# A change to a kernel

A Trainium2 kernel in Tile. Each change is traced through the code before it is run; then its result is given, and at the end why.

## The inputs

From the reference program:

~~~python
D_MODEL = 1024
BATCH = 1
SEQ = 1024
DEPTH = 1
GRID_W = 64
CTX_LEN = 256
RET_HEADS = 8
RET_QK_DIM = 64
RET_V_DIM = 128
RET_QK_WIDTH = RET_HEADS * RET_QK_DIM
RET_V_WIDTH = RET_HEADS * RET_V_DIM
CHUNK = 128
ROPE_BASE = 10000.0
FOURIER_GROUPS = 4
FOURIER_GROUP_DIM = 128
FOURIER_WIDTH = FOURIER_GROUPS * FOURIER_GROUP_DIM
Q_OFF = 0
K_OFF = Q_OFF + RET_QK_WIDTH
V_OFF = K_OFF + RET_QK_WIDTH
G_OFF = V_OFF + RET_V_WIDTH
F_OFF = G_OFF + RET_V_WIDTH
IN_COLS = F_OFF + FOURIER_WIDTH
N_BRANCHES = 2
FFN_DIM = 2816
CONV_W = 3
N_MOD = 6
EPS = 1e-6
kernel_name = "hybrid_retention_fourier_convffn_dit_block"
_drawn_inputs = setup_inputs
def setup_inputs(seed: int = 0) -> dict:
    key = jax.random.key(seed)
    ks = jax.random.split(key, 24)
    def nrm(k, shape, scale):
        return jax.random.normal(k, shape, jnp.float32) * scale
    d = D_MODEL
    base_decay = jnp.log(-jnp.log1p(-(2.0 ** (-5.0 - jnp.arange(RET_HEADS, dtype=jnp.float32)))))
    return {
        "x": nrm(ks[0], (BATCH, SEQ, d), 1.0),
        "c": nrm(ks[1], (BATCH, d), 1.0),
        "ctx": nrm(ks[2], (BATCH, CTX_LEN, d), 1.0),
        "c_ctx": nrm(ks[3], (d,), 1.0),
        "w_mod": nrm(ks[4], (DEPTH, d, N_MOD * d), 0.5 * d ** -0.5),
        "b_mod": nrm(ks[5], (DEPTH, N_MOD * d), 0.01),
        "norm1_w": 1.0 + nrm(ks[6], (DEPTH, d), 0.05),
        "w_in": nrm(ks[7], (DEPTH, d, IN_COLS), d ** -0.5),
        "ret_decay_f": base_decay[None] + nrm(ks[8], (DEPTH, RET_HEADS), 0.1),
        "ret_decay_b": base_decay[None] + nrm(ks[9], (DEPTH, RET_HEADS), 0.1),
        "w_ret_out": nrm(ks[10], (DEPTH, RET_V_WIDTH, d), RET_V_WIDTH ** -0.5),
        "w_four_out": nrm(ks[11], (DEPTH, FOURIER_WIDTH, d), FOURIER_WIDTH ** -0.5),
        "w_branch_gate": nrm(ks[12], (DEPTH, d, N_BRANCHES * d), d ** -0.5),
        "b_branch_gate": nrm(ks[13], (DEPTH, N_BRANCHES * d), 0.01),
        "w_out": nrm(ks[14], (DEPTH, d, d), d ** -0.5),
        "norm2_w": 1.0 + nrm(ks[15], (DEPTH, d), 0.05),
        "w_up": nrm(ks[16], (DEPTH, d, 2 * FFN_DIM), d ** -0.5),
        "conv_w": nrm(ks[17], (DEPTH, CONV_W, 2 * FFN_DIM), CONV_W ** -0.5),
        "conv_b": nrm(ks[18], (DEPTH, 2 * FFN_DIM), 0.01),
        "w_down": nrm(ks[19], (DEPTH, FFN_DIM, d), FFN_DIM ** -0.5),
        "final_norm_w": 1.0 + nrm(ks[20], (d,), 0.05),
    }
def setup_inputs(seed=0):
    import zlib
    import numpy as np
    out = dict(_drawn_inputs(seed))
    spreads = {}
    factors = {'b_mod': 4.894, 'norm1_w': 4.289, 'b_branch_gate': 33.104, 'norm2_w': 3.36, 'conv_b': 8.0}
    for name, (base, spread) in spreads.items():
        noise = np.random.default_rng([zlib.crc32(name.encode()), seed]).standard_normal(out[name].shape)
        drawn = base * np.exp(spread * noise) if base else spread * noise
        out[name] = __import__('jax').numpy.asarray(drawn.astype(out[name].dtype))
    for name, factor in factors.items():
        out[name] = (out[name] * factor).astype(out[name].dtype)
    return out
~~~

## The kernel

This version passes the check below.

~~~python
from contextlib import ExitStack
import concourse.bass as bass
import concourse.tile as tile
from concourse import mybir
from concourse.masks import make_identity
from concourse._compat import with_exitstack
F32 = mybir.dt.float32
F32R = mybir.dt.float32r
I32 = mybir.dt.int32
AF = mybir.ActivationFunctionType
ALU = mybir.AluOpType
PSUM = bass.MemoryType.PSUM
DRAM = bass.MemoryType.DRAM
P = 128
D = 1024
L = 1024
LC = 256
KD = D // P
NT = L // P
H = 8
QK = 64
FF = 2816
NF = FF // P
EPS = 1e-6
GRID_W = 64
T4 = 17
WPRI = 0
ONACT = (1, 1, 0)
MODS = (2, 2, 2, 2)
ONPOOL = (3,5)
SPLIT_U = ((1, 0),)
LOG2E = 1.4426950408889634
MAGIC = 12582912.0
LN2_HI = -0.693359375
LN2_LO = 2.12194440e-4
EXP_C = [1.0, 0.5, 1.0 / 6, 1.0 / 24, 1.0 / 120, 1.0 / 720, 1.0 / 5040]
@with_exitstack
def tile_block(ctx: ExitStack, tc: tile.TileContext, a: dict, out: bass.AP):
    nc = tc.nc
    V, S, T, G = nc.vector, nc.scalar, nc.tensor, nc.gpsimd
    dma = nc.sync.dma_start
    def tt(out, in0, in1, op):
        V.tensor_tensor(out=out, in0=in0, in1=in1, op=op)
    def tsc(out, in0, s1, op0, s2=None, op1=None):
        if op1 is None:
            V.tensor_scalar(out=out, in0=in0, scalar1=s1, scalar2=None, op0=op0)
        else:
            V.tensor_scalar(out=out, in0=in0, scalar1=s1, scalar2=s2, op0=op0, op1=op1)
    def stt(out, in0, s, in1, op0, op1):
        V.scalar_tensor_tensor(out=out, in0=in0, scalar=s, in1=in1, op0=op0, op1=op1)
    ADD, SUB, MUL = ALU.add, ALU.subtract, ALU.mult
    const = ctx.enter_context(tc.tile_pool(name="const", bufs=1))
    wp = ctx.enter_context(tc.tile_pool(name="wp", bufs=2))
    ap = ctx.enter_context(tc.tile_pool(name="ap", bufs=4))
    dr = ctx.enter_context(tc.tile_pool(name="dr", bufs=1, space=DRAM))
    ident = const.tile([P, P], F32, name="ident")
    make_identity(nc, ident)
    silrow = const.tile([P, D], F32, name="silrow")
    modc = const.tile([P, 4, KD], F32, name="modc")
    sel = const.tile([P, 2], F32, name="sel")
    bmodc = const.tile([P, 6, KD], F32, name="bmodc")
    norms = const.tile([P, 2, KD], F32, name="norms")
    a1 = const.tile([P, KD, 2], F32, name="a1")
    b1 = const.tile([P, KD, 2], F32, name="b1")
    a2 = const.tile([P, KD], F32, name="a2")
    b2 = modc[:, 2, :]
    bbg = const.tile([P, 16], F32, name="bbg")
    convw = const.tile([P, 2 * NF, 3], F32, name="convw")
    convb = const.tile([P, 2 * NF], F32, name="convb")
    mhalf = const.tile([P, 4], F32, name="mhalf")
    epsc = const.tile([P, 1], F32, name="epsc")
    ycx = silrow[:, :LC]
    ones = const.tile([P, 256], F32, name="ones")
    V.memset(mhalf, -0.5)
    V.memset(epsc, EPS)
    r_d = dr.tile([H, P, L], F32, name="r_d")
    sr_d = dr.tile([KD, P, L], F32, name="sr_d")
    t_d = dr.tile([KD, P, L], F32, name="t_d")
    g_d = [dr.tile([1, L], F32, name=f"g_d{i}") for i in range(2)]
    def split(hi, lo, src):
        S.copy(hi, src)
        tt(lo, src, hi.bitcast(F32), SUB)
    def wload(w, i, name, scale=None, pool=None):
        hi, lo = ((pool or wp).tile([P, 2048], F32R, tag=f"w{n}", name=f"{name}{i}{n}") for n in ("hi", "lo"))
        for s in range(2):
            raw = wp.tile([P, 1024], F32, tag="wraw", bufs=3, name=f"{name}{i}r{s}")
            dma(raw, w[i, s])
            if scale is not None:
                tt(raw, raw, scale, MUL)
            c = slice(s * 1024, s * 1024 + 1024)
            with tc.high_priority(offset=WPRI):
                split(hi[:, c], lo[:, c], raw)
        return hi, lo
    def wload_k(w, i, name, k=KD, scale=None, pool=None):
        return view(wload(w, i, name, scale, pool), "p (k n) -> p k n", k=k)
    def mm3(o, l, r, first, last):
        T.matmul(o, l[0], r[0], start=first, stop=False)
        T.matmul(o, l[0], r[1], start=False, stop=False)
        T.matmul(o, l[1], r[0], start=False, stop=last)
    def view(w, rest, **kw):
        return tuple(t.rearrange(rest, **kw) for t in w)
    def pick(w, *idx):
        return tuple(t[idx] for t in w)
    ALL = slice(None)
    def blk(i, n=P):
        return slice(i * n, i * n + n)
    pr = [ctx.enter_context(tc.tile_pool(name="pr0", bufs=2, space=PSUM))]
    kps = ctx.enter_context(ExitStack())
    kp = kps.enter_context(tc.tile_pool(name="kp", bufs=1, space=PSUM))
    rcount = [0]
    def mmt(name):
        return pm[0].tile([P, 1024], F32, tag="mm", name=name)
    pm = []
    def rt(name):
        rcount[0] += 1
        return pr[rcount[0] % len(pr)].tile([P, 512], F32, tag="r", name=name)
    def mod_cols(pool, sil, w, j):
        ps = rt(f"m1_{j}p")
        for s in range(2):
            raw = pool.tile([P, 1024], F32, tag="mraw", bufs=8, name=f"m1_{j}r{s}")
            dma(raw, w[j, s])
            for q in range(4):
                T.matmul(ps[32 * q:32 * q + 32, :256], sil[:, 4 * s + q, :], raw[:, blk(q, 256)],
                         start=(s == 0), stop=(s == 1), tile_position=(0, 32 * q))
        rows = pool.tile([P, 256], F32, tag="mrows", bufs=2, name=f"m1_{j}rows")
        S.copy(rows, ps[:, :256])
        pc = ps[:, 256:260]
        for b in range(2):
            T.matmul(pc[:, 2 * b:2 * b + 2], rows[:, blk(b)], sel, start=True, stop=True)
        tsc(a1[:, j, :], pc[:, 0:2], bmodc[:, 0, j:j + 1], ADD, 1.0, ADD)
        tsc(a1[:, j, :], a1[:, j, :], norms[:, 0, j:j + 1], MUL)
        tsc(b1[:, j, :], pc[:, 2:4], bmodc[:, 1, j:j + 1], ADD)
    def mod_dot(i):
        raw = wp.tile([P, 1024], F32, tag="wraw", bufs=3, name=f"mt{i}")
        dma(raw, a["wmT"][i])
        q, j = divmod(i, KD)
        acc = const.tile([P, 2], F32, tag="modh", bufs=2, name=f"mh{i}")
        for h in range(2):
            c = blk(h, 512)
            V.scalar_tensor_tensor(out=raw[:, c], in0=raw[:, c], scalar=1.0, in1=silrow[:, c], op0=MUL, op1=MUL,
                                   accum_out=acc[:, h:h + 1])
        stt(modc[:, q, j:j + 1], acc[:, 0:1], acc[:, 1:2], bmodc[:, 2 + q, j:j + 1], ADD, ADD)
        if j == KD - 1:
            if q == 1:
                stt(a2, modc[:, 1, :], 1.0, norms[:, 1, :], ADD, MUL)
            elif q != 2:
                ps = rt(f"gt{q}")
                T.transpose(out=ps[0:KD, 0:P], in_=modc[:, q, :], identity=ident)
                row = const.tile([KD, P], F32, tag="grow", name=f"gr{q}")
                S.copy(row, ps[0:KD, 0:P])
                dma(g_d[q // 3].rearrange("a (k p) -> (a k) p", p=P), row)
    def t2(pool, name, n=512, dt=F32, tag="t2"):
        return pool.tile([P, 512], dt, tag=tag, bufs=T2[tag], name=name)[:, :n]
    def expo(dst, x, pool, n, shift, lim):
        t1, tr, ti = (t2(pool, f"e{c}", n, dt, "t2b") for c, dt in (("k", F32), ("r", F32), ("i", I32)))
        tsc(x, x, -lim, ALU.max, 88.0, ALU.min)
        tsc(t1, x, LOG2E, MUL, MAGIC, ADD)
        tsc(t1, t1, -MAGIC, ADD)
        stt(tr, t1, LN2_HI, x, MUL, ADD)
        stt(tr, t1, LN2_LO, tr, MUL, ADD)
        tsc(ti, t1, 127.0 + shift, ADD)
        V.tensor_single_scalar(ti, ti, 23, op=ALU.logical_shift_left)
        tsc(t1, tr, EXP_C[6], MUL)
        for c in EXP_C[5::-1]:
            stt(t1, t1, c, tr, ADD, MUL)
        stt(dst, t1, 1.0, ti.bitcast(F32), ADD, MUL)
    def rstd_bc(pool, slices, n, name, y=None):
        ps = rt(f"ss{name}")
        for k in range(KD):
            sq = t2(pool, f"sq{name}{k}", n)
            q = 32 * (k % 4)
            S.activation(sq, slices[k], AF.Square)
            T.matmul(ps[q:q + 32, :n], ones[:, 0:32], sq, start=(k < 4), stop=(k >= 4), tile_position=(0, q))
        part = t2(pool, f"pt{name}", n)
        S.copy(part, ps[:, :n])
        T.matmul(ps[:, :n], ones[:, 128:256], part, start=True, stop=True)
        if y is None:
            y = pool.tile([P, 512], F32, tag="tab", bufs=3, name=f"y{name}")[:, :n]
        u, v = (t2(pool, f"{c}{name}", n) for c in "uv")
        S.activation(y, ps[:, :n], AF.Abs_reciprocal_sqrt, bias=epsc, scale=1.0 / D)
        tsc(v, ps[:, :n], 1.0 / D, MUL, EPS, ADD)
        tt(u, y, y, MUL)
        tt(u, u, v, MUL)
        tsc(u, u, -0.5, MUL, 1.5, ADD)
        tt(y, y, u, MUL)
        return y
    def h_slice(src, y, hi, lo, k, col, on_act):
        m, b = a1[:, k, col:col + 1], b1[:, k, col:col + 1]
        if on_act:
            tt(src, src, y, MUL)
            S.activation(src, src, AF.Identity, bias=b, scale=m)
            split(hi, lo, src)
        else:
            stt(src, src, m, y, MUL, MUL)
            S.activation(hi, src, AF.Identity, bias=b)
            stt(lo, src, b, hi.bitcast(F32), ADD, SUB)
    hT = [tuple(ap.tile([P, KD, 512], F32R, tag="A", name=f"h{t}{n}") for n in "hl") for t in range(2)]
    T2 = {"t2": 5}
    with tc.tile_pool(name="sp", bufs=1) as sp:
        xh = [sp.tile([P, KD, 512], F32, name=f"xh{t}") for t in range(2)]
        ccs = sp.tile([P, KD, 2], F32, name="ccs")
        sil = sp.tile([P, KD, 32], F32, name="sil")
        V.memset(sil, 0.0)
        dma(ccs, a["cc"])
        S.activation(sil[:, :, 0:2], ccs, AF.Silu)
        V.memset(ones[:, 0:128], 1.0)
        V.memset(ones[:, 128:256], 1.0 / 32)
        w0 = [None] * KD
        groups = [(0, slice(0, 256), (0, 1)), (0, slice(256, 512), (2, 3)), (1, slice(0, 512), (4, 5))]
        def load_x(g):
            t, c, _ = groups[g]
            for q in ((0, 1), (2, 3), (4, 5, 6, 7))[g]:
                nk = 4 if g < 2 else 2
                dma(xh[t][:, blk(q % (KD // nk), nk), c], a["xT"][q].rearrange("p (k n) -> p k n", k=nk))
        def x_slices(g):
            t, c, _ = groups[g]
            return [xh[t][:, k, c] for k in range(KD)]
        w0t = [tuple(wp.tile([P, 4, 512], F32R, tag=f"w{n}", name=f"w0{i}{n}") for n in ("hi", "lo")) for i in range(2)]
        def load_w0(q):
            raw = wp.tile([P, 1024], F32, tag="wraw", bufs=3, name=f"w0r{q}")
            dma(raw, a["w_qkv0"][q // 2, q % 2])
            raw = raw.rearrange("p (k n) -> p k n", k=2)
            for k in range(2):
                w0[2 * q + k] = pick(w0t[q // 2], ALL, 2 * (q % 2) + k)
            ks = slice(2 * (q % 2), 2 * (q % 2) + 2)
            split(w0t[q // 2][0][:, ks], w0t[q // 2][1][:, ks], raw)
        def k_step(k, n, ps):
            mm3(ps, pick(hT[n // 4], ALL, k, blk(n % 4)), w0[k], k == 0, k == KD - 1)
        def h_step(g, k):
            t, c, _ = groups[g]
            h_slice(xh[t][:, k, c], ys[g], hT[t][0][:, k, c], hT[t][1][:, k, c], k, 0, ONACT[g])
        def k_steps(g, k):
            for n in groups[g][2]:
                k_step(k, n, psk[n])
        def mod(k):
            if k < KD:
                mod_cols(sp, sil, a["wm1"], k)
                if k % 2 == 0:
                    load_w0(k // 2)
        def rms(g):
            c = groups[g][1]
            return rstd_bc(sp, x_slices(g), c.stop - c.start, f"x{g}")
        psk = [kp.tile([P, 512], F32, name=f"pk{n}") for n in range(6)]
        load_x(0)
        for t, n in ((bmodc, "bmodc"), (norms, "norms"), (sel, "sel")):
            dma(t, a[n])
        ys = [rms(0)]
        mod(0)
        h_step(0, 0)
        k_steps(0, 0)
        load_x(1)
        ys.append(rms(1))
        mod(1)
        h_step(1, 0)
        k_steps(1, 0)
        for g in range(2):
            h_step(g, 1)
            k_steps(g, 1)
        load_x(2)
        mod(2)
        ys.append(rms(2))
        h_step(2, 0)
        for g in range(2):
            h_step(g, 2)
            k_steps(g, 2)
        k_steps(2, 0)
        h_step(2, 1)
        mod(3)
        for k in range(1, KD):
            mod(k + 3)
            if k + 2 < KD:
                h_step(0, k + 2)
                h_step(1, k + 2)
            if k + 1 < KD:
                h_step(2, k + 1)
            if k == 4:
                cs = [sp.tile([P, 4, 256], F32, tag="mraw", bufs=8, name=f"cs{i}") for i in range(2)]
                for i in range(2):
                    dma(cs[i], a["ctxT"][:, 4 * i:4 * i + 4, :])
                rstd_bc(sp, [cs[k // 4][:, k % 4, :] for k in range(KD)], LC, "c", ycx)
            if k > 2:
                k_steps(0, k)
                k_steps(1, k)
            k_steps(2, k)
        psk += [rt(f"pk{n}") for n in (6, 7)]
        for k in range(KD):
            for n in (6, 7):
                k_step(k, n, psk[n])
        wg0 = wload_k(a["w_g"], 0, "wg")
    T2 = {"t2": 3, "t2b": 3}
    with tc.tile_pool(name="rp", bufs=1) as rp:
        def t4(name, shape=(4, 256), dt=F32):
            return rp.tile([P, *shape], dt, tag="t4", bufs=T4, name=name)
        ctt = [t4(f"ctt{i}") for i in range(2)]
        hc = [tuple(t4(f"hc{i}{n}", dt=F32R) for n in "hl") for i in range(2)]
        kcs = t4("kcs", (2, 512))
        s0_all = rp.tile([P, H, P], F32, name="s0_all")
        dec = rp.tile([P, 32], F32, name="dec")
        lg = rp.tile([P, 32], F32, name="lg")
        expc = rp.tile([P, 6], F32, name="expc")
        ropec = rp.tile([P, NT, 2, 32], F32, name="ropec")
        decm = rp.tile([P, 4, P], F32, name="decm")
        sm = rp.tile([P, 56], F32, name="sm")
        smx = rp.tile([P, 56], F32, name="smx")
        for t, n in ((ropec, "ropec"), (dec, "dec"), (expc, "expc"), (decm, "decm")):
            dma(t, a[n])
        for i in range(2):
            dma(ctt[i], a["ctxT"][:, 4 * i:4 * i + 4, :])
        def decay_tables(p):
            x = t2(rp, f"dx{p}", tag="t2b")
            tab = rp.tile([P, 4, P], F32, tag="tab", bufs=1, name=f"tab{p}")
            for i in range(2):
                h = 2 * p + i
                tsc(x[:, blk(i)], decm[:, 0, :], lg[:, h:h + 1], MUL)
                stt(x[:, blk(i)], decm[:, 1, :], lg[:, 8 + h:9 + h], x[:, blk(i)], MUL, ADD)
                tsc(x[:, blk(2 + i)], decm[:, 2 + i, :], lg[:, 24 + 2 * p + i:25 + 2 * p + i], MUL)
            expo(tab.rearrange("p a b -> p (a b)"), x, rp, 512, -3, 84.0)
            for i in range(2):
                stt(tab[:, i, :], ident, 0.125, tab[:, i, :], MUL, ADD)
            return tab
        def in_proj(wk, t, ps):
            for n in range(4):
                for k in range(KD):
                    mm3(ps[:, n, :], pick(hT[t], ALL, k, blk(n)), wk(k), k == 0, k == KD - 1)
        def rope(ps, dst, n0, nt, name):
            pv = ps.rearrange("p n (g two d) -> p n g two d", two=2, d=32)
            qv = dst.rearrange("p n (g two d) -> p n g two d", two=2, d=32)
            c = ropec[:, n0:n0 + nt, 0, :].unsqueeze(2).broadcast_to([P, nt, 4, 32])
            s = ropec[:, n0:n0 + nt, 1, :].unsqueeze(2).broadcast_to([P, nt, 4, 32])
            prod = []
            for i in range(2):
                u, w = [t2(rp, f"ro{name}{i}{j}", P * nt, tag="t2b").rearrange("p (n g d) -> p n g d", n=nt, g=4)
                        for j in range(2)]
                tt(u, pv[:, :, :, 0, :], s if i else c, MUL)
                tt(w, pv[:, :, :, 1, :], c if i else s, MUL)
                prod.append((u, w))
            for i in range(2):
                tt(qv[:, :, :, i, :], *prod[i], ADD if i else SUB)
        def ctx_proj(wk, name):
            ps = rt(name).rearrange("p (n c) -> p n c", n=2)
            for n in range(2):
                for k in range(KD):
                    mm3(ps[:, n, :], pick(hc[k // 4], ALL, k % 4, blk(n)), wk(k), k == 0, k == KD - 1)
            return ps
        def ctx_state(p, wk):
            vc = t2(rp, f"vc{p}").rearrange("p (n c) -> p n c", n=2)
            S.copy(vc, ctx_proj(wk, f"vc{p}"))
            kcfb = t2(rp, f"kcfb{p}").rearrange("p (j h f d) -> p j h f d", j=2, h=2, f=2)
            for j in range(2):
                for f in range(2):
                    c = 16 + 16 * j + 8 * f + 2 * p
                    tt(kcfb[:, j, :, f, :], kcs[:, j, blk(p)].rearrange("p (h d) -> p h d", h=2),
                       sm[:, c:c + 2].unsqueeze(2).broadcast_to([P, 2, QK]), MUL)
            ps = rt(f"s0{p}")
            for i in range(2):
                for j in range(2):
                    T.matmul(ps[:, blk(i)], kcfb[:, j, i].rearrange("p a b -> p (a b)"), vc[:, j, blk(i)],
                             start=(j == 0), stop=(j == 1))
            S.copy(s0_all[:, 2 * p:2 * p + 2, :], ps[:, :256].rearrange("p (h e) -> p h e", h=2))
        def retention(p, qkr, vt, tab, sg):
            kfb = [t4(f"kfb{p}{i}", (NT, P)) for i in range(2)]
            qT = t4(f"qT{p}", (L,))
            kT = t4(f"kT{p}", (L,))
            for i in range(2):
                for t in range(2):
                    for f in range(2):
                        S.mul(kfb[i][:, 4 * t:4 * t + 4, blk(f, QK)], qkr[t][:, :, P + QK * i:P + QK * i + QK],
                              sm[:, 8 * f + 2 * p + i:8 * f + 2 * p + i + 1])
            for i, dst in ((1, kT), (0, qT)):
                for t in range(2):
                    ps = rt(f"tr{p}{t}{i}")
                    for n in range(4):
                        T.transpose(out=ps[:, blk(n)], in_=qkr[t][:, n, blk(i)], identity=ident)
                    S.copy(dst[:, blk(t, 512)], ps)
            qfb, ss = [], []
            for i in range(2):
                h = 2 * p + i
                hp = blk(i, QK)
                qfb.append(t4(f"qfb{h}", (L,)))
                ss.append(t4(f"ss{h}", (NT, P)))
                s = ss[i]
                S.copy(s[0:64, 0, :], s0_all[0:64, h, :])
                S.copy(s[64:128, NT - 1, :], s0_all[64:128, h, :])
                kv = [rt(f"kv{h}{t}") for t in range(2)]
                for n in range(NT):
                    T.matmul(kv[n // 4][:, blk(n % 4)], kfb[i][:, n, :], vt[n // 4][:, n % 4, blk(i)],
                             start=True, stop=True)
                for n in range(NT - 1):
                    stt(s[0:64, n + 1, :], s[0:64, n, :], sm[0:64, 48 + h:49 + h],
                        kv[n // 4][0:64, blk(n % 4)], MUL, ADD)
                    m = NT - 1 - n
                    stt(s[64:128, m - 1, :], s[64:128, m, :], sm[64:128, 48 + h:49 + h],
                        kv[m // 4][64:128, blk(m % 4)], MUL, ADD)
                for f in range(2):
                    tt(qfb[i][blk(f, QK), :].rearrange("p (n c) -> p n c", n=NT),
                       qT[hp, :].rearrange("p (n c) -> p n c", n=NT),
                       tab[hp, 2 + f, :].unsqueeze(1).broadcast_to([QK, NT, P]), MUL)
            for i in range(2):
                for t in range(2):
                    h = 2 * p + i
                    hp = blk(i, QK)
                    sc = rt(f"sc{h}{t}")
                    for n in range(4):
                        c = blk(4 * t + n)
                        T.matmul(sc[:, blk(n)], kT[hp, c], qT[hp, c], start=True, stop=True)
                    pt = t2(rp, f"pt{h}{t}").rearrange("p (n c) -> p n c", n=4)
                    tt(pt, sc.rearrange("p (n c) -> p n c", n=4),
                       tab[:, i, :].unsqueeze(1).broadcast_to([P, 4, P]), MUL)
                    o = rt(f"o{h}{t}")
                    for n in range(4):
                        T.matmul(o[:, blk(n)], pt[:, n, :], vt[t][:, n, blk(i)], start=True, stop=False)
                        T.matmul(o[:, blk(n)], qfb[i][:, blk(4 * t + n)], ss[i][:, 4 * t + n, :],
                                 start=False, stop=True)
                    st = rp.tile([P, 4, 6], F32, tag="st", bufs=2, name=f"st{h}{t}")
                    mv = rp.tile([P, 4, 2], F32, tag="mv", bufs=2, name=f"mv{h}{t}")
                    rs = rp.tile([P, 4], F32, tag="rst", bufs=2, name=f"rst{h}{t}")
                    nm = rp.tile([P, 4], F32, tag="nm", bufs=2, name=f"nm{h}{t}")
                    for n in range(4):
                        V.bn_stats(st[:, n, :], o[:, blk(n)])
                        V.bn_aggr(mv[:, n, :], st[:, n, :])
                    tsc(rs, mv[:, :, 1], EPS, ADD)
                    G.tensor_tensor(out=rs, in0=rs, in1=mhalf, op=ALU.pow)
                    stt(nm, mv[:, :, 0], -1.0, rs, MUL, MUL)
                    on = t2(rp, f"on{h}{t}").rearrange("p (n c) -> p n c", n=4)
                    for n in range(4):
                        S.activation(on[:, n, :], o[:, blk(n)], AF.Identity, bias=nm[:, n:n + 1],
                                     scale=rs[:, n:n + 1])
                    ot = rt(f"ot{h}{t}")
                    for n in range(4):
                        T.transpose(out=ot[:, blk(n)], in_=on[:, n, :], identity=ident)
                    ro = t2(rp, f"rr{h}{t}")
                    tt(ro, ot, sg[i][:, blk(t, 512)], MUL)
                    dma(r_d[h][:, blk(t, 512)], ro)
        def gate_proj(p, w):
            sg = []
            for i in range(2):
                ps = mmt(f"g{p}{i}")
                for t in range(2):
                    for k in range(KD):
                        mm3(ps[:, blk(t, 512)], pick(w, ALL, k, blk(i)), pick(hT[t], ALL, k), k == 0, k == KD - 1)
                sg.append(t4(f"sg{p}{i}", (L,)))
                S.activation(sg[i], ps, AF.Silu)
            return sg
        def qkv_tiles(p):
            return [t4(f"qkr{p}{t}") for t in range(2)], [t4(f"v{p}{t}") for t in range(2)]
        qkr, vt = qkv_tiles(0)
        for n in range(NT):
            ps = psk[n].rearrange("p (n c) -> p n c", n=1)
            t, c = n // 4, slice(n % 4, n % 4 + 1)
            S.copy(qkr[t][:, c, :], ps[:, :, 0:256])
            S.copy(vt[t][:, c, :], ps[:, :, 256:512])
            if n % 4 == 3:
                rope(qkr[t], qkr[t], 4 * t, 4, f"0{t}")
        kps.close()
        pm.append(ctx.enter_context(tc.tile_pool(name="pm", bufs=2, space=PSUM)))
        pr.append(ctx.enter_context(tc.tile_pool(name="pr1", bufs=2, space=PSUM)))
        cs = [ctt[k // 4][:, k % 4, :] for k in range(KD)]
        for k in range(KD):
            h_slice(cs[k], ycx, hc[k // 4][0][:, k % 4, :], hc[k // 4][1][:, k % 4, :], k, 1, True)
        expo(lg, dec, rp, 32, 0, 87.0)
        tsc(lg, lg, -1.0, MUL)
        for f in range(2):
            tsc(smx[:, blk(f, 8)], lg[:, blk(f, 8)], expc[:, f:f + 1], MUL)
            for i in range(2):
                tsc(smx[:, 16 + 16 * i + 8 * f:24 + 16 * i + 8 * f], lg[:, blk(f, 8)],
                    expc[:, 2 + 2 * i + f:3 + 2 * i + f], MUL)
        tsc(smx[:, 48:56], lg[:, 16:24], float(P), MUL)
        expo(sm, smx, rp, 56, 0, 87.0)
        tab = decay_tables(0)
        sg = gate_proj(0, wg0)
        for i in range(2):
            w = wload_k(a["w_kc"], i, "wkc")
            S.copy(kcs[:, :, blk(i, 256)], ctx_proj(lambda k: pick(w, ALL, k), f"kc{i}"))
        for p in range(4):
            w = wload_k(a["w_v"], p, "wvc")
            ctx_state(p, lambda k: pick(w, ALL, k))
        dma(silrow, a["crow"].partition_broadcast(P))
        S.activation(silrow, silrow, AF.Silu)
        mods = list(range(4 * KD))
        def run_mods(n):
            for _ in range(min(n, len(mods))):
                mod_dot(mods.pop(0))
        retention(0, qkr, vt, tab, sg)
        for p in range(1, 4):
            qkr, vt = qkv_tiles(p)
            w = wload_k(a["w_qk"], p - 1, "wqk")
            for t in range(2):
                ps = mmt(f"qk{p}{t}").rearrange("p (n c) -> p n c", n=4)
                in_proj(lambda k: pick(w, ALL, k), t, ps)
                S.copy(qkr[t], ps)
                rope(qkr[t], qkr[t], 4 * t, 4, f"{p}{t}")
            w = wload_k(a["w_v"], p, "wv")
            for t in range(2):
                ps = mmt(f"v{p}{t}").rearrange("p (n c) -> p n c", n=4)
                in_proj(lambda k: pick(w, ALL, k), t, ps)
                S.copy(vt[t], ps)
            tab = decay_tables(p)
            run_mods(MODS[0])
            sg = gate_proj(p, wload_k(a["w_g"], p, "wg"))
            run_mods(MODS[1])
            retention(p, qkr, vt, tab, sg)
        for t, n in ((bbg, "bbg"), (convw, "convw"), (convb, "convb")):
            dma(t, a[n])
        def gate(w, js, cs, ss, name):
            pss = [mmt(f"{name}{c}") for c in cs]
            for t in range(2):
                for j, ps in zip(js, pss):
                    for k in range(KD):
                        mm3(ps[:, blk(t, 512)], pick(w, ALL, k, blk(j)), pick(hT[t], ALL, k), k == 0, k == KD - 1)
            for c, ps, s in zip(cs, pss, ss):
                S.activation(s, ps, AF.Sigmoid, bias=bbg[:, c:c + 1])
        for i in range(4):
            w = wload_k(a["w_bg"], i, "wbr")
            for j in range(2):
                s = t4(f"sr{2 * i + j}", (L,))
                gate(w, (j,), (2 * i + j,), (s,), "gr")
                dma(sr_d[2 * i + j], s)
                run_mods(MODS[2])
    with tc.tile_pool(name="zp", bufs=1) as zp, tc.tile_pool(name="fp", bufs=1) as fp:
        z = tuple(zp.tile([P, 4, L], F32R, name=f"z{n}") for n in "hl")
        fourc = zp.tile([P, 2304], F32, name="fourc")
        cdft = zp.tile([P, 256], F32, name="cdft")
        dma(fourc, a["fourc"])
        dma(cdft, a["cdft"])
        def fourier(g, ps):
            f = fp.tile([P, L], F32, tag="f", name=f"f{g}")
            S.copy(f, ps)
            eo = fp.tile([P, L], F32, tag="eo", name=f"eo{g}")
            e, o = eo[:, :512], eo[:, 512:]
            tt(e, f[:, :512], f[:, 512:], ADD)
            tt(o, f[:, :512], f[:, 512:], SUB)
            F = fp.tile([P, L], F32, tag="F", name=f"F{g}")
            for op, c in ((SUB, 1), (ADD, 256)):
                tt(F[:, c:c + 255], o[:, 1:256], o[:, 511:256:-1], op)
            S.copy(F[:, 0:1], o[:, 0:1])
            S.copy(F[:, 511:512], o[:, 256:257])
            tt(F[:, 768:1024], e[:, 0:256], e[:, 256:512], ADD)
            d = f[:, 0:256]
            tt(d, e[:, 0:256], e[:, 256:512], SUB)
            for op, c in ((SUB, 513), (ADD, 640)):
                tt(F[:, c:c + 127], d[:, 1:128], d[:, 255:128:-1], op)
            S.copy(F[:, 512:513], d[:, 0:1])
            S.copy(F[:, 767:768], d[:, 128:129])
            X = fp.tile([P, 10, P], F32, tag="X", name=f"X{g}")
            C, SN = cdft[:, 0:128], cdft[:, 128:256]
            for lo, blocks in ((0, [(0, C), (1, C), (2, SN), (3, SN)]), (4, [(4, C), (5, SN)]),
                               (6, [(6, cdft), (7, cdft)])):
                pc = rt(f"X{g}{lo}")
                c = 0
                for b, m in blocks:
                    n = m.shape[1]
                    T.matmul(pc[:, c:c + n], F[:, blk(b)], m, start=True, stop=True)
                    c += n
                V.tensor_copy(X[:, lo:lo + c // P, :], pc[:, :c].rearrange("p (b n) -> p b n", n=P))
            po, pe = rt(f"zo{g}"), rt(f"ze{g}")
            for i in range(2):
                T.matmul(po[:, 0:256], X[:, i, :], fourc[:, blk(i, 256)], start=(i == 0), stop=(i == 1))
            for i in range(2):
                T.matmul(po[:, 256:512], X[:, 2 + i, :], fourc[:, blk(2 + i, 256)], start=(i == 0), stop=(i == 1))
            T.matmul(pe[:, 0:128], X[:, 4, :], fourc[:, 1024:1152], start=True, stop=True)
            T.matmul(pe[:, 128:256], X[:, 5, :], fourc[:, 1152:1280], start=True, stop=True)
            for i in range(4):
                T.matmul(pe[:, 256:512], X[:, 6 + i, :], fourc[:, 1280 + 256 * i:1536 + 256 * i],
                         start=(i == 0), stop=(i == 3))
            q = fp.tile([P, 384], F32, tag="q", bufs=1, name=f"q{g}")
            S.copy(q[:, 0:256], po[:, 256:512])
            S.copy(q[:, 256:384], pe[:, 128:256])
            zf = fp.tile([P, L], F32, tag="zf", bufs=1, name=f"zf{g}")
            tt(zf[:, 1:512:2], po[:, 0:256], q[:, 0:256], SUB)
            tt(zf[:, 1023:512:-2], po[:, 0:256], q[:, 0:256], ADD)
            tt(zf[:, 2:511:4], pe[:, 0:128], q[:, 256:384], SUB)
            tt(zf[:, 1022:513:-4], pe[:, 0:128], q[:, 256:384], ADD)
            S.copy(zf[:, 0:1024:4], pe[:, 256:512])
            split(z[0][:, g, :], z[1][:, g, :], zf)
        for i in range(2):
            w = wload_k(a["w_f"], i, "wf")
            for j in range(2):
                ps = mmt(f"f{i}{j}")
                for t in range(2):
                    for k in range(KD):
                        mm3(ps[:, blk(t, 512)], pick(w, ALL, k, blk(j)), pick(hT[t], ALL, k), k == 0, k == KD - 1)
                fourier(2 * i + j, ps)
        wfo = None
        for i in range(4):
            w = wload_k(a["w_bg"], 4 + i, "wbf")
            if i % 2 == 0:
                wfo = wload_k(a["w_four"], i // 2, "wfo", 4, pool=zp)
            ss = [fp.tile([P, L], F32, tag="s", bufs=2, name=f"s{2 * i + j}") for j in range(2)]
            if i == 3:
                gate(w, (0, 1), (14, 15), ss, "gf")
            for j in range(2):
                m = 2 * i + j
                if i < 3:
                    gate(w, (j,), (8 + m,), (ss[j],), "gf")
                ps = mmt(f"fo{m}")
                for t in range(2):
                    for k in range(4):
                        mm3(ps[:, blk(t, 512)], pick(wfo, ALL, k, blk(m % 4)), pick(z, ALL, k, blk(t, 512)),
                            k == 0, k == 3)
                tt(ss[j], ss[j], ps, MUL)
                dma(t_d[m], ss[j])
                run_mods(MODS[3])
    def load_r(t):
        r = tuple(ap.tile([P, KD, 512], F32R, tag="A", name=f"r{t}{n}") for n in "hl")
        for q in range(4):
            raw = wp.tile([P, 1024], F32, tag="wraw", bufs=3, name=f"rraw{t}{q}")
            raw = raw.rearrange("p (h n) -> p h n", h=2)
            hs = slice(2 * q, 2 * q + 2)
            dma(raw, r_d[hs, :, blk(t, 512)].rearrange("h p n -> p h n"))
            split(r[0][:, hs, :], r[1][:, hs, :], raw)
        return r
    cp = ctx.enter_context(tc.tile_pool(name="cp", bufs=1))
    acc = [cp.tile([P, 4, L], F32, name=f"acc{t}") for t in range(2)]
    h2 = []
    def sum_sq(junk, src, ss, i):
        S.activation(junk, src, AF.Square, accum_out=ss[:, i:i + 1])
    def rms_rstd(ss):
        tt(ss[:, 0:1], ss[:, 0:1], ss[:, 1:2], ADD)
        tsc(ss[:, 0:1], ss[:, 0:1], 1.0 / D, MUL, EPS, ADD)
        G.tensor_tensor(out=ss[:, 0:1], in0=ss[:, 0:1], in1=mhalf[:, 0:1], op=ALU.pow)
        return ss[:, 0:1]
    def ssq(name):
        return const.tile([P, 2], F32, tag="ssq", bufs=8, name=f"ssq{name}")
    with tc.tile_pool(name="mp", bufs=2) as mp, tc.tile_pool(name="bp", bufs=2) as bp:
        g1 = mp.tile([P, L], F32, tag="g1", bufs=1, name="g1")
        dma(g1, g_d[0].partition_broadcast(P))
        r = load_r(0)
        for t in range(2):
            y = tuple((ap if t == 0 else bp).tile([P, KD, 512], F32R, tag="A" if t == 0 else "B", name=f"y{t}{n}")
                      for n in "hl")
            for i in range(4):
                w = wload_k(a["w_ret"], i, f"wr{t}")
                sr = mp.tile([P, 2, 512], F32, tag="xn", bufs=4, name=f"sr{t}{i}")
                tf = mp.tile([P, 2, 512], F32, tag="xn", bufs=4, name=f"tf{t}{i}")
                ms = slice(2 * i, 2 * i + 2)
                dma(sr, sr_d[ms, :, blk(t, 512)].rearrange("m p n -> p m n"))
                dma(tf, t_d[ms, :, blk(t, 512)].rearrange("m p n -> p m n"))
                ps = mmt(f"re{t}{i}").rearrange("p (m n) -> p m n", m=2)
                for j in range(2):
                    for k in range(KD):
                        mm3(ps[:, j, :], pick(w, ALL, k, blk(j)), pick(r, ALL, k), k == 0, k == KD - 1)
                for j in (slice(0, 2),) if i < 3 else (slice(0, 1), slice(1, 2)):
                    tt(sr[:, j], sr[:, j], ps[:, j], MUL)
                    tt(sr[:, j], sr[:, j], tf[:, j], ADD)
                    ys = slice(2 * i + j.start, 2 * i + j.stop)
                    split(y[0][:, ys, :], y[1][:, ys, :], sr[:, j])
            for n in range(4):
                dma(acc[t][:, n, :], a["xn"][4 * t + n])
            for i in range(4):
                w = wload_k(a["w_out"], i, f"wo{t}")
                if t == 0 and i == 2:
                    r = load_r(1)
                ps = mmt(f"wo{t}{i}").rearrange("p (n c) -> p n c", n=4) if i < 3 else None
                gb = g1[:, blk(i, 256)].unsqueeze(1)
                for n in range(4):
                    pn = ps[:, n, :] if i < 3 else rt(f"wo{t}{i}{n}")[:, :256]
                    for k in range(KD):
                        mm3(pn, pick(y, ALL, k, blk(n)), pick(w, ALL, k), k == 0, k == KD - 1)
                    if i == 3:
                        d = acc[t][:, n, blk(i, 256)]
                        tmp = mp.tile([P, L], F32, tag="xn", bufs=4, name=f"xt{t}{i}{n}")[:, :256]
                        tt(tmp, pn, g1[:, blk(i, 256)], MUL)
                        tt(d, d, tmp, ADD)
                        sum_sq(pn, d, sqs[n], 1)
                if i < 3:
                    tmp = mp.tile([P, 4, 256], F32, tag="xn", bufs=4, name=f"xt{t}{i}")
                    d = acc[t][:, :, blk(i, 256)]
                    tt(tmp, ps, gb.broadcast_to([P, 4, 256]), MUL)
                    tt(d, d, tmp, ADD)
                if i == 2:
                    sqs = [ssq(f"b{t}{n}") for n in range(4)]
                    junk = mp.tile([P, L], F32, tag="xn", bufs=4, name=f"junk{t}")
                    for n in range(4):
                        sum_sq(junk[:, 0:768], acc[t][:, n, 0:768], sqs[n], 0)
            h2.append(tuple(ap.tile([P, KD, 512], F32R, tag="A", name=f"h2{t}{n}") for n in "hl"))
            dg = mp.tile([P, 4, P], F32, tag="dg", bufs=1, name=f"dg{t}")
            for n in range(4):
                tsc(dg[:, n, :], ident, rms_rstd(sqs[n]), MUL)
            ps = rt(f"rb{t}")
            T.matmul(ps, ones[:, 0:128], dg.rearrange("p n c -> p (n c)"), start=True, stop=True)
            rb = mp.tile([P, 512], F32, tag="rb", bufs=1, name=f"rb{t}")
            S.copy(rb, ps)
            for k in range(KD):
                ps = rt(f"tr{t}{k}")
                for n in range(4):
                    T.transpose(out=ps[:, blk(n)], in_=acc[t][:, n, blk(k)], identity=ident)
                hf = mp.tile([P, 512], F32, tag="rraw", bufs=2, name=f"h2f{t}{k}")
                hi, lo = h2[t][0][:, k, :], h2[t][1][:, k, :]
                stt(hf, ps, a2[:, k:k + 1], rb, MUL, MUL)
                S.activation(hi, hf, AF.Identity, bias=b2[:, k:k + 1])
                stt(lo, hf, b2[:, k:k + 1], hi.bitcast(F32), ADD, SUB)
    with tc.tile_pool(name="ff", bufs=2) as ff:
        g2 = ff.tile([P, L], F32, tag="g2", bufs=1, name="g2")
        fnw = ff.tile([P, L], F32, tag="fnw", bufs=1, name="fnw")
        dma(g2, g_d[1].partition_broadcast(P))
        dma(fnw, a["fnw"].partition_broadcast(P))
        pts = []
        def down(q):
            last = q == NF // 2 - 1
            w = wload_k(a["w_down"], q, "wd", 2, scale=g2)
            for n in range(NT):
                src = acc[n // 4][:, n % 4, :]
                ss = ssq(f"f{n}") if last else None
                for c in range(2):
                    ps = rt(f"d{q}{n}{c}")
                    for k in range(2):
                        mm3(ps, pick(pts[q], ALL, k, blk(n)), pick(w, ALL, k, blk(c, 512)), k == 0, k == 1)
                    d = src[:, blk(c, 512)]
                    tt(d, d, ps, ADD)
                    if last:
                        sum_sq(ps, d, ss, c)
                if last:
                    rs = rms_rstd(ss)
                    ot = ff.tile([P, L], F32, tag="t", bufs=5, name=f"out{n}")
                    for c in ((0, 1024),) if n < NT - 2 else ((0, 512), (512, 1024)):
                        c = slice(*c)
                        if n in ONPOOL:
                            S.mul(ot[:, c], src[:, c], rs)
                            G.tensor_tensor(out=ot[:, c], in0=ot[:, c], in1=fnw[:, c], op=MUL)
                        else:
                            stt(ot[:, c], src[:, c], rs, fnw[:, c], MUL, MUL)
                        dma(out[blk(n), c], ot[:, c])
        for i in range(NF):
            w = wload_k(a["w_up"], i, "wu")
            u = []
            for j in range(2):
                c = i + NF * j
                if (i, j) in SPLIT_U:
                    halves = [rt(f"u{i}{j}{t}") for t in range(2)]
                    pss = [(halves[t], 512 * t, 512) for t in range(2)]
                else:
                    ps = mmt(f"u{i}{j}")
                    halves = [ps[:, blk(t, 512)] for t in range(2)]
                    pss = [(ps, 0, L)]
                for t in range(2):
                    for k in range(KD):
                        mm3(halves[t], pick(w, ALL, k, blk(j)), pick(h2[t], ALL, k), k == 0, k == KD - 1)
                tl = ff.tile([P, L], F32, tag="t", bufs=5, name=f"t{i}{j}")
                for ps, o, n in pss:
                    S.activation(tl[:, o:o + n], ps, AF.Identity, bias=convb[:, c:c + 1], scale=convw[:, c, 1:2])
                for ps, o, n in pss:
                    e = min(o + n, L - 1)
                    stt(tl[:, o + 1:e + 1], ps[:, 0:e - o], convw[:, c, 0:1], tl[:, o + 1:e + 1], MUL, ADD)
                    b = max(o - 1, 0)
                    stt(tl[:, b:o + n - 1], ps[:, b + 1 - o:n], convw[:, c, 2:3], tl[:, b:o + n - 1], MUL, ADD)
                u.append(tl)
            S.activation(u[0], u[0], AF.Gelu_apprx_tanh)
            tt(u[0], u[0], u[1], MUL)
            if i % 2 == 0:
                pt = tuple(ff.tile([P, 2, L], F32R, tag=f"p{n}", name=f"p{i}{n}") for n in "hl")
            split(pt[0][:, i % 2, :], pt[1][:, i % 2, :], u[0])
            if i % 2 == 1:
                pts.append(pt)
                if i > 1:
                    down(i // 2 - 1)
        down(NF // 2 - 1)
def _layouts(x, c, ctx, c_ctx, w_mod, b_mod, norm1_w, w_in, ret_decay_f, ret_decay_b, w_ret_out, w_four_out,
             w_branch_gate, b_branch_gate, w_out, norm2_w, w_up, conv_w, conv_b, w_down, final_norm_w):
    import numpy as np
    f32 = np.float32
    C = np.ascontiguousarray
    def cols(w, idx):
        kt = w.shape[0] // P
        s = w[:, idx].reshape(kt, P, len(idx)).transpose(1, 0, 2).reshape(P, 2, -1)
        return s.transpose(1, 0, 2)
    def chunks(w, groups):
        return C(np.stack([cols(w, g) for g in groups]))
    def rng(a, n):
        return np.arange(a, a + n)
    o = {}
    xs, cx = x[0], ctx[0]
    xT = xs.T.reshape(KD, P, 2, 512).transpose(2, 1, 0, 3)
    x0 = xT[0].reshape(P, 2, 4, 2, 256).transpose(3, 1, 0, 2, 4).reshape(4, P, 1024)
    x1 = xT[1].reshape(P, 4, 1024).transpose(1, 0, 2)
    o["xT"] = C(np.concatenate([x0, x1]))
    o["xn"] = C(xs.reshape(NT, P, D))
    o["ctxT"] = C(cx.T.reshape(KD, P, LC).transpose(1, 0, 2))
    o["cc"] = C(np.stack([c[0], c_ctx], -1).reshape(KD, P, 2).transpose(1, 0, 2))
    wm, bm = w_mod[0], b_mod[0]
    pair = lambda i0, i1: [np.concatenate([rng(i0 * D + P * j, P), rng(i1 * D + P * j, P)]) for j in range(KD)]
    o["wm1"] = chunks(wm, pair(1, 0))
    o["wmT"] = C(wm.reshape(D, 6, KD, P)[:, [2, 4, 3, 5]].transpose(1, 2, 3, 0).reshape(4 * KD, P, D))
    o["crow"] = C(c[0:1])
    bs = bm.reshape(6, KD, P)
    o["bmodc"] = C(bs[[1, 0, 2, 4, 3, 5]].transpose(2, 0, 1))
    o["norms"] = C(np.stack([norm1_w[0], norm2_w[0]]).reshape(2, KD, P).transpose(2, 0, 1))
    o["fnw"] = C(final_norm_w[None])
    wi = w_in[0]
    ko, vo, go, fo = 512, 1024, 2048, 3072
    qk = [np.concatenate([rng(P * p, P), rng(ko + P * p, P)]) for p in range(4)]
    qkv0 = np.concatenate([qk[0], rng(vo, 256)])
    o["w_qkv0"] = C(np.stack([cols(wi[512 * i:512 * i + 512], qkv0) for i in range(2)]))
    o["w_qk"] = chunks(wi, qk[1:])
    o["w_v"] = chunks(wi, [rng(vo + 256 * p, 256) for p in range(4)])
    o["w_g"] = chunks(wi, [rng(go + 256 * p, 256) for p in range(4)])
    o["w_f"] = chunks(wi, [rng(fo + 256 * i, 256) for i in range(2)])
    o["w_kc"] = chunks(wi, [rng(ko + 256 * i, 256) for i in range(2)])
    o["w_bg"] = chunks(w_branch_gate[0], [rng(256 * i, 256) for i in range(8)])
    o["bbg"] = C(b_branch_gate[0].reshape(16, P).T)
    o["w_ret"] = chunks(w_ret_out[0], [rng(256 * i, 256) for i in range(4)])
    o["w_four"] = chunks(w_four_out[0], [rng(512 * i, 512) for i in range(2)])
    o["w_out"] = chunks(w_out[0], [rng(256 * i, 256) for i in range(4)])
    o["w_up"] = chunks(w_up[0], [np.concatenate([rng(P * i, P), rng(FF + P * i, P)]) for i in range(NF)])
    o["w_down"] = C(w_down[0].reshape(NF // 2, 2, P, D))
    o["convw"] = C(conv_w[0].T.reshape(2 * NF, P, 3).transpose(1, 0, 2))
    o["convb"] = C(conv_b[0].reshape(2 * NF, P).T)
    df, db = ret_decay_f[0], ret_decay_b[0]
    dec = np.empty((P, 32), f32)
    dec[:, 0:8], dec[:, 8:16] = df, db
    dec[:64, 16:24], dec[64:, 16:24] = df, db
    for h in range(H):
        r = slice(64 * (h % 2), 64 * (h % 2) + 64)
        dec[r, 24 + 2 * (h // 2)], dec[r, 25 + 2 * (h // 2)] = df[h], db[h]
    o["dec"] = dec
    s = np.arange(P)
    l = np.arange(LC).reshape(2, P)
    o["expc"] = C(np.stack([127 - s, s, 255 - l[0], l[0], 255 - l[1], l[1]], -1).astype(f32))
    d = s[None, :] - s[:, None]
    one = np.ones((P, 1))
    o["decm"] = C(np.stack([np.maximum(d, 0), np.maximum(-d, 0), one * (s + 1), one * (128 - s)], 1).astype(f32))
    t = np.arange(L)
    inv = (f32(10000.0) ** (-np.arange(16, dtype=f32) / f32(16))).astype(f32)
    ang = np.concatenate([(t // GRID_W).astype(f32)[:, None] * inv, (t % GRID_W).astype(f32)[:, None] * inv], 1)
    cs = np.stack([np.cos(ang), np.sin(ang)], 1).astype(f32)
    o["ropec"] = C(cs.reshape(NT, P, 2, 32).transpose(1, 0, 2, 3))
    def dft(ll, kk, n, fn):
        return fn(2 * np.pi * ((ll[:, None] * kk[None, :]) % n) / n)
    sc = 1.0 / np.sqrt(1024.0 * 128.0)
    j, m = 2 * np.arange(256) + 1, 2 * np.arange(128) + 1
    l0, q = np.arange(256), np.arange(256)
    sp = lambda w: [w[:128], w[128:]]
    four = sp(dft(l0, j, 1024, np.cos)) + sp(dft(l0 + 1, j, 1024, np.sin)) \
        + [dft(s, m, 512, np.cos), dft(s + 1, m, 512, np.sin)] \
        + [w for u, v in zip(sp(dft(l0, q, 256, np.cos)), sp(-dft(l0, q, 256, np.sin))) for w in (u, v)]
    o["fourc"] = C((np.concatenate(four, 1) * sc).astype(f32))
    o["cdft"] = C(np.concatenate([dft(s, s, 128, np.cos), dft(s, s, 128, np.sin)], 1).astype(f32))
    sel = np.zeros((P, 2), f32)
    sel[0::32, 0] = 1
    sel[1::32, 1] = 1
    o["sel"] = sel
    return o
def kernel(**inputs):
    import numpy as np
    import concourse.bacc as bacc
    from concourse.bass_utils import run_bass_kernel_spmd
    arrays = _layouts(**{k: np.asarray(v) for k, v in inputs.items()})
    nc = bacc.Bacc("TRN2", target_bir_lowering=False, num_devices=1)
    aps = {n: nc.dram_tensor(n, v.shape, mybir.dt.from_np(v.dtype), kind="ExternalInput").ap()
           for n, v in arrays.items()}
    out = nc.dram_tensor("out", (L, D), F32, kind="ExternalOutput").ap()
    with tile.TileContext(nc, schedule_with_timeline_sim=True) as tc:
        tile_block(tc, aps, out)
    r = run_bass_kernel_spmd(nc, [arrays], core_ids=[0])
    return r.results[0]["out"].reshape(1, L, D)
~~~

## The check

Each version is built for the chip and then run in the instruction-level simulator with its race detector on. The run must end, and the outputs must be finite and agree with the reference within bounds. A version can fail by a data race, a semaphore race, a deadlock, NaN or inf, wrong values, a read of memory that it has not written, or a refusal by the build. The simulator fills memory that was never written with NaN and refuses most reads of bytes that still belong to an earlier tile. Tile gives a tile its slot at its first write; tiles of one tag take their slots in the order in which the code first writes them, while other ready work may be reordered; a deadlock over slots is found when the kernel is built.

## Change 1, to the kernel above

~~~diff
--- before.py
+++ after.py
@@ -287,7 +287,7 @@
             for n in (6, 7):
                 k_step(k, n, psk[n])
         wg0 = wload_k(a["w_g"], 0, "wg")
-    T2 = {"t2": 3, "t2b": 3}
+    T2 = {"t2": 5, "t2b": 1}
     with tc.tile_pool(name="rp", bufs=1) as rp:
         def t4(name, shape=(4, 256), dt=F32):
             return rp.tile([P, *shape], dt, tag="t4", bufs=T4, name=name)
~~~

### Trace

1. The diff has one hunk. It rebinds `T2` from `{"t2": 3, "t2b": 3}` to `{"t2": 5, "t2b": 1}`, just before pool `rp` opens. It touches the slot counts of two SBUF tags in `rp`, through `bufs=T2[tag]` in `t2`. It touches no PSUM bank, index, shape or explicit semaphore.

2. Which calls see the new values? `t2` is a nested function that reads `T2` from its enclosing function when it is called. The `sp` phase calls (`rstd_bc`, tag "t2") ran with the earlier `T2 = {"t2": 5}`. Calls with pool `rp` come after the edit and read 5 and 1. Both keys exist, so no lookup fails.

3. Space: every tile from `t2` is `[P, 512]` at 4 bytes, 2048 bytes per partition. Before, 3 + 3 slots gave 12288 bytes. After, 5 + 1 slots also give 12288 bytes. The total of `rp` is unchanged, so the size question closes.

4. Users of "t2" in `rp`: `vc`, `kcfb`, `pt`, `on`, `rr`. Does a longer rotation hurt any of them? Each is written whole before its reads: `S.copy(vc, ...)` fills 2*256 columns, and the four `kcfb` multiplies fill j, f = 0, 1. `pt` is filled by one tensor operation, `on` by four activations, and `ro` by one multiply. Five slots hold at least as many live tiles as three did, so this tag closes.

5. Users of "t2b": `rope` (`u`, `w`), `expo` (`t1`, `tr`, `ti`) and `decay_tables` (`x`). The question is how many must be live at once. The first use in code order is `rope(qkr[t], qkr[t], 4 * t, 4, "00")`, reached at n = 3 of the loop over `NT`.

6. Trip i = 0 of `rope`: `tt(u, pv[:, :, :, 0, :], c, MUL)` is the first write of u0 and takes slot 0, the only one. Then `tt(w, pv[:, :, :, 1, :], s, MUL)` is the first write of w0, so it needs a slot of the same tag. Slot 0 is free only after u0's last reader, `tt(qv[:, :, :, 0, :], *prod[0], SUB)`. That instruction takes both u0 and w0 as inputs. So w0's write waits for u0's release, u0's release waits for the subtraction, and the subtraction waits for w0's write.

7. Could reordering open this cycle? With three slots the fourth tile w1 had to wait as well. There the subtraction for half 0 reads u0 and w0 and writes half 0 of `qkr`. Half 0 is read by u0 and u1 but not by w1, so it can run before w1's write, and the slots come free. That resolves four tiles against the old constant of 3. With one slot the subtraction itself consumes the tile that cannot be placed, so no order works. Writing w0 first is excluded, since tiles of one tag are first written in code order, and it would give the mirror-image cycle anyway.

8. Trip i = 1 and the second call at n = 7 have the same shape: u1 and w1 are both inputs of the ADD. The later `rope` calls for p = 1 to 3 repeat it. None is reached before the first cycle.

9. `expo(lg, dec, rp, 32, 0, 87.0)` is checked separately. `tsc(t1, x, LOG2E, ...)` takes the slot, then `stt(tr, t1, LN2_HI, x, MUL, ADD)` is tr's first write and reads t1. The tile t1 is also read by the next `stt`, by `ti`'s input and by the Horner chain. So tr cannot receive t1's slot before t1 is finished with, and t1 cannot finish without tr. This is a second certain cycle.

10. `decay_tables(0)`: `x` holds the slot and `tsc(t1, x, ...)` must read it while writing t1. Here the old count of 3 was exactly enough for x, t1 and tr, with `ti` taking x's slot after its last read. With one slot it is a third cycle.

11. Could stale bytes or a race appear instead? Reusing slot 0 for w0 while u0 is pending would need the allocator to skip u0's release. A release depends on all accessors of the tile, so allocation holds w0 back rather than overwriting u0.

12. Weighing: the space sum is equal and the "t2" tag is sound. The "t2b" tag has one slot where a single vector instruction needs two distinct tiles as inputs. The earliest fault, in the first `rope` call, does not depend on schedule. The forecast is a slot deadlock found when the kernel is built, before any value is computed.

Verdict before the run: it deadlocks (chance of passing: 2 in 100).

### Result

The version deadlocked.

~~~text
DeadlockException: Deadlock detected!
Tile ro0001_792 (needed by I-794, InstTensorTensor from kernel.py::43) is waiting for a slot of tag 't2b' of pool 'rp' (bufs=1); all of that tag's slots are held by ro0000_791.
Tile vc3_1379 (needed by I-1380, InstMatmult from kernel.py::97) is waiting for a slot of tag 'r' of pool 'pr1' (bufs=2); all of that tag's slots are held by vc1_1235, vc2_1307.
Tile v10_1954 (needed by I-1955, InstMatmult from kernel.py::97) is waiting for a slot of tag 'mm' of pool 'pm' (bufs=2); all of that tag's slots are held by qk10_1728, qk11_1836.
Tile wg1hi_2190 (needed by I-2194, InstTensorCopy from kernel.py::81) is waiting for a slot of tag 'whi' of pool 'wp' (bufs=2); all of that tag's slots are held by wv1hi_1944, wvc3hi_1368.
Tile wqk1r1_2596 (needed by I-2597, InstDMACopy from kernel.py::87) is waiting for a slot of tag 'wraw' of pool 'wp' (bufs=3); all of that tag's slots are held by wg1r0_2192, wg1r1_2196, wqk1r0_2592.
If the tiles on a line above must be live at the same time, raise bufs= for their tag or give some of them another tag.
  line 851, in kernel: with tile.TileContext(nc, schedule_with_timeline_sim=True) as tc:
~~~

## Trying a fix

Step 6 found this fault: I-794 needs a 't2b' slot for ro0001_792 while ro0000_791 holds the only one. Steps 9 and 10 name the same slip in `expo` and `decay_tables`. Moving the temporaries of `rope` and `expo` into the five "t2" slots leaves only `x` in "t2b".

~~~diff
--- before.py
+++ after.py
@@ -153,5 +153,5 @@
         return pool.tile([P, 512], dt, tag=tag, bufs=T2[tag], name=name)[:, :n]
     def expo(dst, x, pool, n, shift, lim):
-        t1, tr, ti = (t2(pool, f"e{c}", n, dt, "t2b") for c, dt in (("k", F32), ("r", F32), ("i", I32)))
+        t1, tr, ti = (t2(pool, f"e{c}", n, dt) for c, dt in (("k", F32), ("r", F32), ("i", I32)))
         tsc(x, x, -lim, ALU.max, 88.0, ALU.min)
         tsc(t1, x, LOG2E, MUL, MAGIC, ADD)
@@ -330,5 +330,5 @@
             prod = []
             for i in range(2):
-                u, w = [t2(rp, f"ro{name}{i}{j}", P * nt, tag="t2b").rearrange("p (n g d) -> p n g d", n=nt, g=4)
+                u, w = [t2(rp, f"ro{name}{i}{j}", P * nt).rearrange("p (n g d) -> p n g d", n=nt, g=4)
                         for j in range(2)]
                 tt(u, pv[:, :, :, 0, :], s if i else c, MUL)
~~~

In code order `rope` holds at most four tiles of "t2" and `expo` three, against five slots; `vc` and `kcfb` hold two, and `pt`, `on` and `rr` are finished before the next `rope`. Only `x` uses "t2b", and each `x` ends inside its `expo`. The space stays 12288 bytes. The risk is an ordering between `retention` and `rope` tiles that now share a tag, which looks safe because code order itself never needs a sixth slot. Chance of passing: 92 in 100.

The patched version passed the check.

The patched version passed, so the patch cures the slot fault in the checked build; it was not run on a chip. The run does not prove the `expo` hunk alone, nor show that hunk to be needed. Both counts of change 1 stand, yet "t2" loses part of its gain: `rope` and `expo` now share its five slots with `pt`, `on` and `rr`.

## Why change 1 failed

The rule that decides the case is that tiles of one tag share its `bufs` slots, and a slot is freed only after every accessor of its tile. Two different tiles of one tag that are inputs of one instruction therefore need two slots at once. The message shows which tile waits and which holds the only slot, and the code shows that one subtraction in `rope` reads both. Before the change, `"t2b": 3` protected these lines, since `rope`, `expo` and `decay_tables` each get by with three slots.

On a chip. The build stops while the instructions are being ordered, so no program exists and nothing reaches a chip.

The trace in hindsight. Step 6 decided it, and the message confirms the pair of tiles that it names. Recounts hold: 6 slots of 2048 bytes give 12288 bytes before the change, after it and in the patched version. Step 7's question, whether reordering could open the cycle, is settled by the build. The further cycles of steps 9 and 10 are not named by the message and were not run as separate faults; they follow from the same kind of count. The patched version has neither, because the `expo` temporaries take "t2" slots and `x` alone keeps "t2b".

To carry over. When slots move between tags at an equal byte total, count for each reduced tag how many of its tiles a single instruction reads or writes together, and how many must be live at once in each helper even in the best order that the dependences allow (three in `rope`, though it writes four tiles before the first subtraction in code order); fewer slots than that deadlocks the build.
